# A change to a kernel

A Trainium2 kernel in Tile. Each change is traced through the code before it is run; then its result is given, and at the end why.

## The inputs

From the reference program:

~~~python
D_MODEL = 1024
BATCH = 1
SEQ = 1024
DEPTH = 1
EPS = 1e-6
POOL_WINDOWS = (2, 4, 8, 16)
N_POOL_GROUPS = len(POOL_WINDOWS)
POOL_WIDTH = D_MODEL // 2
POOL_GC = POOL_WIDTH // N_POOL_GROUPS
HEAD_DIM = 64
N_Q_HEADS = (D_MODEL // 2) // HEAD_DIM
N_KV_HEADS = 2
GROUP = N_Q_HEADS // N_KV_HEADS
ATTN_WIDTH = N_Q_HEADS * HEAD_DIM
KV_WIDTH = N_KV_HEADS * HEAD_DIM
WINDOW = 128
BLOCK = 128
NEG_INF = -1e30
ROPE_THETA = 500000.0
ROT_DIM = HEAD_DIM // 4
N_BRANCHES = 2
GATE_WIDTH = N_BRANCHES * D_MODEL
IN_SPLITS = (POOL_WIDTH, POOL_WIDTH + ATTN_WIDTH, POOL_WIDTH + ATTN_WIDTH + KV_WIDTH,
             POOL_WIDTH + ATTN_WIDTH + 2 * KV_WIDTH)
IN_WIDTH = POOL_WIDTH + ATTN_WIDTH + 2 * KV_WIDTH + GATE_WIDTH
D_FF = 4 * D_MODEL
kernel_name = "hybrid_pool_swa_sink_gated_block"
_drawn_inputs = setup_inputs
def setup_inputs(seed: int = 0) -> dict:
    key = jax.random.key(seed)
    ks = jax.random.split(key, 16)
    nrm = jax.random.normal
    f32 = jnp.float32
    def gain(k):
        return 1.0 + 0.1 * nrm(k, (DEPTH, D_MODEL), f32)
    return {
        "x": nrm(ks[0], (BATCH, SEQ, D_MODEL), f32),
        "g_mix_pre": gain(ks[1]),
        "w_in": nrm(ks[2], (DEPTH, D_MODEL, IN_WIDTH), f32) * D_MODEL ** -0.5,
        "b_in": 0.02 * nrm(ks[3], (DEPTH, IN_WIDTH), f32),
        "w_pool": nrm(ks[4], (DEPTH, N_POOL_GROUPS, POOL_GC, POOL_GC), f32) * POOL_GC ** -0.5,
        "pool_scale": 1.0 + 0.1 * nrm(ks[5], (DEPTH, POOL_WIDTH), f32),
        "attn_sinks": 0.5 * nrm(ks[6], (DEPTH, N_Q_HEADS), f32),
        "w_branch_pool": nrm(ks[7], (DEPTH, POOL_WIDTH, D_MODEL), f32) * POOL_WIDTH ** -0.5,
        "w_branch_attn": nrm(ks[8], (DEPTH, ATTN_WIDTH, D_MODEL), f32) * ATTN_WIDTH ** -0.5,
        "w_out": nrm(ks[9], (DEPTH, D_MODEL, D_MODEL), f32) * D_MODEL ** -0.5,
        "g_mix_post": gain(ks[10]),
        "g_mlp_pre": gain(ks[11]),
        "w_up": nrm(ks[12], (DEPTH, D_MODEL, D_FF), f32) * D_MODEL ** -0.5,
        "w_down": nrm(ks[13], (DEPTH, D_FF, D_MODEL), f32) * D_FF ** -0.5,
        "g_mlp_post": gain(ks[14]),
    }
def setup_inputs(seed=0):
    import zlib
    import numpy as np
    out = dict(_drawn_inputs(seed))
    spreads = {}
    factors = {'b_in': 3.3, 'attn_sinks': 8.0}
    for name, (base, spread) in spreads.items():
        noise = np.random.default_rng([zlib.crc32(name.encode()), seed]).standard_normal(out[name].shape)
        drawn = base * np.exp(spread * noise) if base else spread * noise
        out[name] = __import__('jax').numpy.asarray(drawn.astype(out[name].dtype))
    for name, factor in factors.items():
        out[name] = (out[name] * factor).astype(out[name].dtype)
    return out
~~~

## The kernel

This version passes the check below. Parts that the changes do not touch are left out, as marked.

~~~python
import numpy as np
from contextlib import ExitStack
import concourse.bass as bass
import concourse.tile as tile
from concourse import mybir
from concourse._compat import with_exitstack
F32 = mybir.dt.float32
F32R = mybir.dt.float32r
AF = mybir.ActivationFunctionType
ALU = mybir.AluOpType
AX = mybir.AxisListType
P = 128
S = 1024
D = 1024
NT = S // P
NK = D // P
EPS = 1e-6
NEG = -1e30
WINDOWS = (2, 4, 8, 16)
NH = 8
HD = 64
ROT = 16
THETA = 500000.0
F = 4096
NF = F // P
HEAD_ORDER = (0, 4, 1, 5, 2, 6, 3, 7)
PASSES = ((0, 0), (0, 1), (1, 0))
C_ID = 0
C_MASK = C_ID + P
C_COS = C_MASK + 2 * P
C_SIN = C_COS + NT * 8
C_CNT = C_SIN + NT * 8
C_N = C_CNT + 16
V_G = 0
V_BU = V_G + 8
V_BG = V_BU + 4
V_PS = V_BG + 16
V_ONE = V_PS + 4
V_N = V_ONE + 1
@with_exitstack
def block_kernel(ctx: ExitStack, tc, xt, x, consts, vecs, sinks, b_qkv, g_post, g_mlp, g_mlp_post,
                 w_qkv, w_u, w_g, w_pool, w_bp, w_ba, w_o, w_up, w_dn, x1_dram, spill, wbp_dram, f_dram, out):
    nc = tc.nc
    act, dve, pool, pe = nc.scalar, nc.vector, nc.gpsimd, nc.tensor
    cp = ctx.enter_context(tc.tile_pool(name="cp", bufs=1))
    bcp = ctx.enter_context(tc.tile_pool(name="bcp", bufs=2))
    st = ctx.enter_context(tc.tile_pool(name="st", bufs=3))
    wp = ctx.enter_context(tc.tile_pool(name="wp", bufs=6))
# ... lines 49 to 55 stand in the diff
        return f"{s}_{cnt[0]}"
    def stage(shape):
        return st.tile([P] + shape, F32, tag="st", name=nm("st"))
    def wslot(shape):
        return wp.tile([P] + shape, F32R, tag="wh", name=nm("wh"))
    yp_pool = tc.tile_pool(name="yy", bufs=4, side="right")
    yy = yp_pool.__enter__()
    ga_ = ctx.enter_context(tc.tile_pool(name="ga", bufs=6))
    ap_pool = tc.tile_pool(name="ap", bufs=1)
    ap_ = ap_pool.__enter__()
    def at(tag, bufs, shape, dt=F32):
        return ap_.tile([P] + shape, dt, tag=tag, name=nm(tag), bufs=bufs)
    def bank(tag, shape=None):
        return psum["pool"].tile([P] + (shape or [512]), F32, tag=tag, name=nm(tag), bufs=psum["bufs"][tag])
    def small(n=8, tag="sm"):
        return sp.tile([P, n], F32, tag=tag, name=nm(tag))
    def flat(t):
        return t.rearrange("p a b -> p (a b)")
    def f32(ap):
        return ap.bitcast(F32)
    def split(hi, lo, src, eng=dve, first=None):
        if first is None:
            act.copy(hi, src)
        else:
            first.tensor_copy(hi, src)
        eng.tensor_tensor(lo, src, f32(hi), ALU.subtract)
    def rsqrt(out_r, sums, n):
        s = small()
        act.activation(s[:, :n], sums, AF.Sqrt, scale=1.0 / D, bias=eps)
        ms = small()
        dve.tensor_scalar(ms[:, :n], sums, 1.0 / D, EPS, ALU.mult, ALU.add)
        r = small()
        dve.reciprocal(r[:, :n], s[:, :n])
        t = small()
        if n == 1:
            dve.scalar_tensor_tensor(t[:, :1], r[:, :1], r[:, :1], ms[:, :1], ALU.mult, ALU.mult)
        else:
            dve.tensor_tensor(t[:, :n], r[:, :n], r[:, :n], ALU.mult)
            dve.tensor_tensor(t[:, :n], t[:, :n], ms[:, :n], ALU.mult)
        dve.tensor_scalar(t[:, :n], t[:, :n], -0.5, 1.5, ALU.mult, ALU.add)
        dve.tensor_tensor(out_r, r[:, :n], t[:, :n], ALU.mult)
    ROOT_D = D ** -0.5
    def rsqrt_sum(out_r, a, b, n=1):
        s = small()
        ms = small()
        if n == 1:
            act.activation(s[:, :1], a, AF.Sqrt, bias=b)
            dve.tensor_tensor(ms[:, :1], a, b, ALU.add)
        else:
            dve.tensor_tensor(ms[:, :n], a, b, ALU.add)
            act.activation(s[:, :n], ms[:, :n], AF.Sqrt)
        r = small()
        dve.reciprocal(r[:, :n], s[:, :n])
        t = small()
        if n == 1:
            dve.scalar_tensor_tensor(t[:, :1], r[:, :1], r[:, :1], ms[:, :1], ALU.mult, ALU.mult)
        else:
            dve.tensor_tensor(t[:, :n], r[:, :n], r[:, :n], ALU.mult)
            dve.tensor_tensor(t[:, :n], t[:, :n], ms[:, :n], ALU.mult)
        dve.tensor_scalar(t[:, :n], t[:, :n], -0.5, 1.5, ALU.mult, ALU.add)
        dve.tensor_tensor(out_r, r[:, :n], t[:, :n], ALU.mult)
    cst = cp.tile([P, C_N], F32, name="cst")
    vec = cp.tile([P, V_N], F32, name="vec")
    snk = cp.tile([P, NH], F32, name="snk")
    nsnk = cp.tile([P, NH], F32, name="nsnk")
    r1 = cp.tile([P, NT], F32, name="r1")
# ... lines 122 to 143 left out
    def mm_q(n, k, bq):
        for j, (xh, h) in enumerate(PASSES):
# ... lines 146 to 149 left out
    def mm_kv(n, k, joint=False):
        for j, (xh, h) in enumerate(PASSES):
# ... lines 152 to 160 left out
    def scaled(t, xs, gk, th, a, b):
        src = xs[:, th * 512 + a:th * 512 + b]
# ... lines 163 to 166 left out
    def square_row(n):
        t = at(*(("qkv", 3) if n % 2 == 0 else ("s4", 4)), [S])
        nc.sync.dma_start(t, x[n])
        act.activation(t, t, AF.Square, accum_out=ssq[:, n:n + 1])
    for k in range(NK):
        xs = at("s4", 4, [S])
# ... lines 173 to 194 left out
        kv = wkv[-1]
# ... lines 196 to 202 left out
        split(kv[:, 0, k % 2, :], kv[:, 1, k % 2, :], ws[:, 512:])
# ... lines 204 to 216 left out
    for n in range(3, NT):
# ... lines 218 to 222 left out
    khi = at("khi", 1, [S], F32R)
    klo = at("klo", 1, [S], F32R)
# ... lines 225 to 227 left out
    def tf_of(n):
        if n not in tfs:
            tfs[n] = flat(yy.tile([P, 2, 512], F32, tag="y", name=nm("tf"))) if n in (2, 3, 7) else at("qkv", 3, [1024])
# ... lines 231 to 235 left out
    def rotate(n):
        tf = tf_of(n)
        t = tf[:, :768].rearrange("p (h d) -> p h d", d=HD)
# ... lines 239 to 249 left out
    def split_v(src, tag, bufs):
        t = at(tag, bufs, [6, HD], F32R)
        pool.memset(f32(t[:, ::5, :]), 0.0)
        split(t[:, 1::3, :], t[:, 2:4, :], src, pool, pool)
        return flat(t)
    def post_qkv(n):
        tf = tfs.pop(n)
        t = tf[:, :768].rearrange("p (h d) -> p h d", d=HD)
# ... lines 258 to 266 left out
        vf = at("vf", 3, [2, HD])
# ... lines 268 to 270 left out
        if n:
            dv = at("df", 1, [2, HD])
            pool.tensor_tensor(dv, vf, vfs.pop(n - 1), ALU.subtract)
            dvs[n] = split_v(dv, "dv", 3)
    scores = {}
    SCALE = HD ** -0.5
# ... lines 277 to 281 left out
    def score(n, g):
        qt = qts[n]
        k0 = max(n - 1, 0) * P
        nk = 2 * P if n else P
        if g == 0:
            scores[n] = at("s8", 3, [2, 4, P])
        s4 = scores[n][:, :, 2 * g:2 * g + 2, :]
        sb = bank("sc", [2, 2, 256])
        for i in range(2):
            m = 2 * g + i
            for j, (qx, kx) in enumerate(((0, klo), (1, khi), (0, khi))):
                for kv in range(2):
                    r = slice(kv * HD, (kv + 1) * HD)
                    pe.matmul(sb[:, kv, i, :nk], qt[r, qx, m * P:(m + 1) * P], kx[r, k0:k0 + nk],
                              start=j == 0, stop=j == 2)
        act.copy(s4, sb[:, :, :, nk - P:nk])
        prev[n, g] = s4, sb[:, :, :, :P] if n else wide(neg)
    prev, soft = {}, {}
    def score_prev(n, g):
        s4, other = prev.pop((n, g))
        dve.copy_predicated(s4, wide(from_prev), other)
    def softmax_max(n):
        s8 = scores[n].rearrange("p a b k -> p (a b) k")
        nmx, es, den = (sp.tile([P, NH], F32, tag=t, name=nm(t)) for t in ("nmx", "es", "den"))
        dve.tensor_reduce(nmx, s8, AX.X, ALU.max)
        dve.scalar_tensor_tensor(nmx, nmx, -SCALE, nsnk, ALU.mult, ALU.min)
        dve.tensor_tensor(es, snk, nmx, ALU.add)
        soft[n] = s8, nmx, es, den
    def softmax_exp(n, heads):
        s8, nmx, es, den = soft[n]
        if heads[0] == 0:
            act.activation(es, es, AF.Exp)
        for h in heads:
            act.activation(s8[:, h], s8[:, h], AF.Exp, scale=SCALE, bias=nmx[:, h:h + 1], accum_out=den[:, h:h + 1])
    def softmax_scale(n):
        s8, nmx, es, den = soft.pop(n)
        dve.tensor_tensor(den, den, es, ALU.add)
        dve.reciprocal(den, den)
        dve.tensor_tensor(s8, s8, den.unsqueeze(2).broadcast_to([P, NH, P]), ALU.mult)
    probs = {}
    def attend_t(n):
        s8 = scores.pop(n)
        pt = [at("s4", 4, [NH, P], F32R) for _ in range(2)]
        bs = bank("sc", [2, 4, P])
        for kv in range(2):
            for m in range(4):
                pe.transpose(bs[:, kv, m], s8[:, kv, m], ident)
        split(*(flat(t) for t in pt), bs.rearrange("p a b k -> p (a b k)"))
        probs[n] = pt, None
    def attend_own(n):
        if n:
            pt = probs[n][0]
            pc = [at("s4", 4, [NH, P], F32R) for _ in range(2)]
            for t, s in zip(pc, pt):
                dve.tensor_tensor(t, f32(s), own_t.unsqueeze(1).broadcast_to([P, NH, P]), ALU.mult)
            probs[n] = pt, pc
    WINDOW = ((HD, 0), (3 * HD, 4 * HD))
    def attend_v(n):
        pt, pc = probs.pop(n)
        yt = yy.tile([P, 2, 512], F32, tag="y", name=nm("yt"))
        vp = ((vs[n - 1], pt), (dvs[n], pc)) if n else ((vs[0], pt),)
        yb = bank("sc", [2, 512])
        mms = [(kv, v, p, ph) for v, p in vp for ph in range(2) for kv in range(2)]
        for j, (kv, v, p, ph) in enumerate(mms):
            c = WINDOW[kv][ph]
# ... lines 347 to 354 stand in the diff
        nc.sync.dma_start(row.rearrange("(n p) -> p n", p=P), r1)
        nc.sync.dma_start(rb, row.unsqueeze(0).broadcast_to([P, S]))
    def load_w(src, shape):
        ws = stage(shape)
        nc.sync.dma_start(ws, src)
        hi, lo = wslot(shape), wslot(shape)
        split(hi, lo, ws)
        return hi, lo
    def mm_fm(bs, whi, wlo, rhs, nk):
        for k in range(nk):
            for th in range(2):
                for hl in range(2):
                    pe.matmul(bs[th], whi[:, k, :], rhs(k, hl, th), start=k == 0 and hl == 0, stop=False)
            for th in range(2):
                pe.matmul(bs[th], wlo[:, k, :], rhs(k, 0, th), start=False, stop=k == nk - 1)
    def xr(k, hl, th):
        return xs_[k][th][:, hl, :]
    OPERAND = {1: "B11", 2: "B21", 3: "B22", 4: "T4", 5: "T1", 6: "T2", 7: "T3"}
    class Pairs:
        def __init__(self, src, big, result, close_first, close0, close1, close_third):
            self.src, self.big, self.result = src, big, result
            self.close_first, self.close0, self.close1 = close_first, close0, close1
            self.close_third = close_third
            self.chain, self.fifth, self.f1 = {}, {}, {}
            self.X = {n: [None] * 4 for n in OPERAND.values()}
            self.raw, self.w, self.sums, self.f0, self.b1 = {}, {}, {}, {}, {}
        def load(self, f, t=None):
            t = stage([NK, P]) if t is None else t
            nc.sync.dma_start(t, self.src[f])
            self.raw[f] = t
        def operand(self, p, i):
            r0, r1_ = self.raw[2 * p], self.raw.get(2 * p + 1)
            if i in (5, 6, 3):
                if p not in self.sums:
                    self.sums[p] = ga_.tile([P, 2, 4, P], F32, tag="ga", name=nm("ws"))
                    dve.tensor_tensor(self.sums[p][:, 0], r1_[:, :4], r1_[:, 4:], ALU.add)
                src, s2 = self.sums[p][:, 0], self.sums[p][:, 1]
                if i == 6:
                    dve.tensor_tensor(s2, src, r0[:, :4], ALU.subtract)
                    src = s2
                elif i == 3:
                    src = r0[:, 4:]
                    dve.tensor_tensor(src, src, s2, ALU.subtract)
            elif i == 7:
                src = r0[:, :4]
                dve.tensor_tensor(src, r0[:, :4], r1_[:, :4], ALU.subtract)
            else:
                src = r0[:, :4] if i == 1 else r0[:, 4:] if i == 2 else r1_[:, 4:]
            t = self.big([2, 4, P]) if i in (5, 6, 7) and p else wslot([2, 4, P])
            split(t[:, 0], t[:, 1], src)
            self.w[p, i] = t[:, 0], t[:, 1]
        def both(self, p, i, j, src, tile_):
            hi, lo = tile_([2, 4, P]), tile_([2, 4, P])
            split(hi, lo, src)
            self.w[p, i], self.w[p, j] = (hi[:, 0], lo[:, 0]), (hi[:, 1], lo[:, 1])
        def sums56(self, p):
            r0, r1_ = self.raw[2 * p], self.raw[2 * p + 1]
            t = self.sums[p] = ga_.tile([P, 2, 4, P], F32, tag="ga", name=nm("ws"))
            dve.tensor_tensor(t[:, 0], r1_[:, :4], r1_[:, 4:], ALU.add)
            dve.tensor_tensor(t[:, 1], t[:, 0], r0[:, :4], ALU.subtract)
        def sums37(self, p):
            r0, r1_ = self.raw[2 * p], self.raw[2 * p + 1]
            dve.tensor_tensor(r0[:, 4:], r0[:, 4:], self.sums[p][:, 1], ALU.subtract)
            dve.tensor_tensor(r0[:, :4], r0[:, :4], r1_[:, :4], ALU.subtract)
        def split56(self, p, tile_):
            self.both(p, 5, 6, self.sums.pop(p), tile_)
# ... lines 421 to 426 left out
        def mm(self, b, p, i, kts=range(4), after=False):
            w, xo = self.w[p, i], self.X[OPERAND[i]]
            for kt in kts:
                for j, (wh, xh) in enumerate(PASSES):
# ... lines 431 to 441 left out
        def start(self, p, b, src=None):
# ... lines 443 to 457 left out
        def m4(self, p):
            b = self.chain.pop(p)
            self.mm(b, p, 4, after=True)
            self.close_third(2 * p + 1, self.f1.pop(p), b)
        def m3(self, p):
            f0, b = self.f0.pop(p), self.fifth.pop(p)
# ... lines 464 to 467 left out
        def m2(self, p):
            b = self.b1.pop(p)
            self.mm(b, p, 2, after=True)
            self.close_first(self.f0[p][:, :512], b)
        def rest(self, p, f1, b6, b7, b5, done=(), then=None, b4=None):
            f0 = self.f0.pop(p)
# ... lines 474 to 500 left out
    def flush(todo):
        while todo:
            todo.pop(0)()
    def ar(shape):
        return ga_.tile([P] + shape, F32R, tag="ga", name=nm("ar"))
    def half(p, i):
        if i == 1:
            gt.f0[p] = ga_.tile([P, S], F32, tag="ga", name=nm("f0"))
        f, b = gt.f0[p], bank("mm")
        for kt in range(4):
            gt.mm(b, p, i, (kt,))
            if kt == 1:
                for th in range(2):
                    if hurry[0]:
                        due[th].append(lambda th=th: flush(between[th]))
                    else:
                        flush(between[th])
            yield 3 * 0.227
        act.copy(f[:, 512:] if i == 1 else f[:, :512], b)
        if i == 2:
            nc.sync.dma_start(f_spill(p), gt.f0.pop(p))
    def load_wb(gi):
        ws = stage([D])
        nc.sync.dma_start(ws, w_bp[gi])
        def parts():
            hi, lo = wb[gi] = wslot([D]), wslot([D])
            sc = vec[:, V_PS + gi:V_PS + gi + 1]
            act.activation(hi, ws, AF.Identity, scale=sc)
            dve.scalar_tensor_tensor(lo, ws, sc, f32(hi), ALU.mult, ALU.subtract)
        (lazy if gi > 1 else between[0]).append(parts)
    def wb_mm(gi):
        whi, wlo = wb[gi]
        t = ga_.tile([P, D], F32, tag="ga", name=nm("wt"))
        bs = [bank("mm") for _ in range(2)]
        for dj, b in enumerate(bs):
            if dj:
                yield 3 * 0.227
            for j, (ph, w) in enumerate(((0, whi), (1, whi), (0, wlo))):
                pe.matmul(b, wpts[0][:, ph, gi, :], w[:, dj * 512:(dj + 1) * 512], start=j == 0, stop=j == 2)
        for dj, b in enumerate(bs):
            act.copy(t[:, dj * 512:(dj + 1) * 512], b)
        nc.sync.dma_start(wbp_dram[:, :, gi, :].rearrange("m c n -> c m n"), t.rearrange("c (m n) -> c m n", n=P))
        yield 3 * 0.227
    wpts = []
    spilled = (8, 9, 0, 1, 2, 3, 4, 5)
    def f_spill(p):
        return u_dram[2 * p - 16] if p > 7 else z_dram[2 * p]
    def others():
        for n in range(4, NT):
            bq[n] = bank("mm")
            for k in range(NK):
                mm_q(n, k, bq[n])
                if n == NT - 1 and k == 3:
                    flush(between[0])
                    flush(between[1])
                if k == NK - 1:
                    pre_q(n)
                yield 3 * 0.227
            if n == 5:
                gt.load(2 * spilled[0])
                between[0].append(lambda: gt.operand(spilled[0], 1))
            bkv[n] = bank("mm", [1, 256])
            for k in range(NK):
                mm_kv(n, k)
                if k == NK - 1:
                    pre_kv(n)
                    rotate(n)
                yield 3 * 0.12
        gt.load(2 * spilled[1])
        steps = [(p, i) for p in spilled + (6, 7) for i in (1, 2)]
        for j, (p, i) in enumerate(steps[:16]):
            if j == 0:
                between[0].append(lambda: gt.operand(*steps[1]))
                between[0].append(lambda: gt.operand(*steps[2]))
            between[0].append(lambda j=j: gt.operand(*steps[j + 3]))
            if i == 1:
                gt.load(2 * steps[j + 4][0])
            gi = 3 - j // 4
            if j in (0, 4, 9, 13):
                load_wb(gi)
            yield from half(p, i)
            if j % 4 == 3:
                flush(lazy)
                yield from wb_mm(gi)
    stream = others()
    owed = [0.0]
    def fill(t):
        owed[0] += t
        while owed[0] > 0:
            c = next(stream, None)
            if c is None:
                owed[0] = 0.0
                return
            owed[0] -= c
    chains = {}
# ... lines 596 to 613 stand in the diff
        nc.sync.dma_start(u, u_dram[gi])
    def pool_diff(gi):
        w, (src, step), u = WINDOWS[gi], chains.pop(gi), pool_raw[gi]
        dve.scalar_tensor_tensor(u[:, w - 1:], src[:, w - 1:], 1.0 / w, u[:, w - 1:], ALU.mult, ALU.subtract)
        dve.tensor_tensor(src[:, :w - 1], src[:, :w - 1], cst[:, C_CNT:C_CNT + w - 1], ALU.mult)
        dve.tensor_tensor(u[:, :w - 1], src[:, :w - 1], u[:, :w - 1], ALU.subtract)
    def pool_split(gi):
        ysp[gi] = [flat(yp_tile([2, 512])) for _ in range(2)]
        split(*ysp[gi], pool_raw.pop(gi))
    def gate_first(f, b):
        act.copy(f, b)
    def gate_close(m, f):
        gate_finish(m, f)
    def gate_finish(m, f):
        dve.tensor_tensor(f, f, rb, ALU.mult)
        if m >= 16:
            chains[m - 16] = f, 0
        else:
            gate_sigmoid(m, f)
    def gate_sigmoid(m, f):
        act.activation(f, f, AF.Sigmoid, bias=vec[:, V_BG + m:V_BG + m + 1])
        nc.scalar.dma_start(z_dram[m], f)
    def gate_close_third(m, f, b):
        act.copy(f[:, :512], b)
        gate_close(m, f)
    def gate_result():
        return flat(yy.tile([P, 2, 512], F32, tag="y", name=nm("z")))
    gt = Pairs([w_g[i] for i in range(16)] + [w_u[i] for i in range(4)], ar, gate_result, gate_first, gate_close,
               gate_close, gate_close_third)
    raw_x = {}
    def load_x(kt, place):
        for k in (kt, 4 + kt):
            t = place()
            nc.sync.dma_start(t, xt[k])
            raw_x.setdefault(kt, []).append(t)
    def scale_gate(kt):
        a = raw_x[kt][0]
        act.activation(a, a, AF.Identity, scale=vec[:, V_G + kt:V_G + kt + 1])
    def sum_gate(kt):
        gb = vec[:, V_G + 4 + kt:V_G + 5 + kt]
        a0, a1, b0, b1 = (t[:, th * 512:(th + 1) * 512] for t in raw_x[kt] for th in range(2))
        dve.tensor_tensor(a0, a1, a0, ALU.subtract)
        dve.scalar_tensor_tensor(a1, b1, gb, a1, ALU.mult, ALU.subtract)
        dve.scalar_tensor_tensor(b1, b1, gb, a0, ALU.mult, ALU.subtract)
        dve.scalar_tensor_tensor(b0, b0, gb, b1, ALU.mult, ALU.subtract)
    def split_gate(kt, place):
        for names, src in zip((("T1", "T3"), ("T4", "T2")), raw_x.pop(kt)):
            hi, lo = place(), place()
            split(flat(hi), flat(lo), src)
            for i, n in enumerate(names):
                gt.X[n][kt] = hi[:, i, :], lo[:, i, :]
    for kt in range(4):
        for n, (k, th) in (("B11", (kt, 0)), ("B21", (4 + kt, 0)), ("B22", (4 + kt, 1))):
            gt.X[n][kt] = xs_[k][th]
    LOW, HIGH = range(4), range(4, 8)
    with tc.manual_schedule(engines={mybir.EngineType.PE, mybir.EngineType.DVE, mybir.EngineType.Activation}):
        rsqrt(r1, ssq[:, :NT], NT)
        make_rb()
        act.activation(warm, r1[:, :1], AF.Exp)
        for n in range(4):
            pre_kv(n)
        pre_q(0)
# ... lines 676 to 685 left out
        score_all(0)
        score_prev(0, 0)
        score_prev(0, 1)
        softmax_max(0)
        fill(1.7)
        post_qkv(1)
        fill(0.7)
        softmax_exp(0, range(3))
        fill(2.5)
        score_all(1)
        softmax_exp(0, range(3, 8))
        score_prev(1, 0)
        score_prev(1, 1)
        fill(0.7)
        softmax_scale(0)
        post_qkv(2)
        softmax_max(1)
        wps = stage([4, P])
        nc.sync.dma_start(wps, w_pool)
        wpt = yy.tile([P, 2, 4, P], F32R, tag="y", name="wpt")
        split(wpt[:, 0], wpt[:, 1], wps)
        wpts.append(wpt)
        fill(3.7)
        for n in range(NT):
            attend_t(n)
            attend_own(n)
            flush(due[0])
            if n + 1 < NT:
                early = 1.0 if n > 2 else 0.0
                softmax_exp(n + 1, range(4))
                fill(early)
                softmax_exp(n + 1, range(4, 8))
                softmax_scale(n + 1)
                flush(lazy)
                fill((5.0 if n == 1 else 4.4) - early)
                hurry[0] = True
                fill(1.4)
                hurry[0] = False
            else:
                fill(4.0)
                split_gate(0, lambda: xp.tile([P, 2, 512], F32R, tag="x", name=nm("T")))
            if n == 6:
                scale_gate(0)
                sum_gate(0)
            attend_v(n)
            flush(due[0])
            flush(due[1])
            hurry[0] = n < NT - 3
            fill(1.2 if n < NT - 1 else 0.0)
            hurry[0] = False
            if n + 2 < NT:
                score_all(n + 2)
                score_prev(n + 2, 0)
                score_prev(n + 2, 1)
            flush(due[1])
            fill({5: 2.0, 6: 2.6, 7: 0.0}.get(n, 0.6))
            if n + 3 < NT:
                post_qkv(n + 3)
            if n == 4:
                load_x(0, lambda: at("qkv", 3, [S]))
                gt.load(16, at("qkv", 3, [NK, P]))
            if n == 6:
# ... lines 748 to 753 stand in the diff
        flush(between[0])
# ... lines 755 to 760 stand in the diff
                                                reuse_waits="tile"))
    psum["bufs"] = {"at": 4, "mm": 4}
    gp_pool = tc.tile_pool(name="gp", bufs=17, reuse_waits="tile")
    gp = gp_pool.__enter__()
    def g32(shape):
        return gp.tile([P] + shape, F32, tag="g", name=nm("g"))
    def gr(shape):
        return gp.tile([P] + shape, F32R, tag="g", name=nm("gr"))
    def g_place():
        return g32([S])
    def load_f0(p):
        f = gt.f0[p] = ga_.tile([P, S], F32, tag="ga", name=nm("f0")) if 1 <= p <= 7 else g32([S])
        nc.sync.dma_start(f, f_spill(p))
        if p not in (6, 7):
            nc.gpsimd.dma_start(f[:, :512], f_spill(p)[:, 512:], accum_op=ALU.add)
    def xp_tile(shape):
        return xp.tile([P] + shape, F32R, tag="x", name=nm("wx"))
    def load_pair_of(p):
        gt.load(2 * p)
        gt.load(2 * p + 1, xp.tile([P, NK, P], F32, tag="x", name=nm("r1")) if p < 6 and p % 2 == 0 else g32([NK, P]))
    with tc.manual_schedule(engines={mybir.EngineType.PE, mybir.EngineType.DVE, mybir.EngineType.Activation,
                                     mybir.EngineType.SP}):
        gt.load(19, g32([NK, P]))
        load_x(1, lambda: flat(yy.tile([P, 2, 512], F32, tag="y", name=nm("xr"))))
        load_x(2, g_place)
        gt.m1(6, bank("mm"), ga_.tile([P, S], F32, tag="ga", name=nm("f0")))
        gt.split37(8, wslot)
        gt.m1(7, bank("mm"), ga_.tile([P, S], F32, tag="ga", name=nm("f0")))
        gt.split56(8, wslot)
        gt.sums56(9)
        gt.sums37(9)
        for p in (6, 7):
            gt.m2(p)
            nc.sync.dma_start(f_spill(p), gt.f0.pop(p))
            if p == 6:
                gt.split37(9, ar)
        gt.split56(9, ar)
        gt.operand(8, 4)
        scale_gate(1)
        held = g32([2, 512])
        b3 = {p: bank("at") for p in (8, 9)}
        gt.mm(b3[8], 8, 3)
        sum_gate(1)
        act.copy(held[:, 0, :], b3[8])
        gt.operand(9, 4)
        gt.mm(b3[9], 9, 3)
        act.copy(held[:, 1, :], b3[9])
        split_gate(1, lambda: gr([2, 512]))
        load_x(3, lambda: flat(yy.tile([P, 2, 512], F32, tag="y", name=nm("xr"))))
        scale_gate(2)
        act.activation(warm, r1[:, :1], AF.Sigmoid)
        late_banks = {(p, i): bank(t) for p, i, t in ((8, 6, "mm"), (8, 7, "mm"), (8, 5, "at"), (8, 4, "at"),
                                                      (9, 6, "mm"), (9, 7, "mm"), (9, 5, "at"), (9, 4, "at"))}
        load_f0(8)
        load_f0(9)
        for kt in range(4):
            for (p, i), b in late_banks.items():
                gt.mm(b, p, i, (kt,))
            if kt < 2:
                sum_gate(kt + 2)
                split_gate(kt + 2, lambda: gr([2, 512]))
            if kt == 0:
                scale_gate(3)
                load_pair_of(0)
                load_f0(0)
            if kt == 1:
                gt.sums56(0)
                gt.sums37(0)
                gt.split56(0, xp_tile)
                gt.split37(0, xp_tile)
    f1s = {}
    def early_sums(p):
        f1 = f1s[p] = gate_result()
        u2, v7 = gt.f0[p][:, 512:], f1[:, :512]
        b6, b7, b5, b4 = (late_banks[p, i] for i in (6, 7, 5, 4))
        dve.tensor_tensor(u2, u2, b6, ALU.add)
        if p == 8:
            gt.start(0, bank("mm"))
        dve.tensor_tensor(v7, u2, b7, ALU.add)
        dve.tensor_tensor(f1[:, 512:], v7, b5, ALU.add)
        dve.tensor_tensor(u2, u2, b5, ALU.add)
        dve.tensor_tensor(v7, v7, b4, ALU.add)
    def early_third(p):
        f0 = gt.f0[p]
        dve.tensor_tensor(f0[:, 512:], f0[:, 512:], held[:, p - 8, :], ALU.add)
        gate_close(2 * p, gt.f0.pop(p))
    asp = [[None, None], [None, None]]
# ... lines 848 to 859 stand in the diff
        asp[th][kh] = (hi, lo)
    def attn_lo(th, kh):
        hi, lo = asp[th][kh]
        dve.tensor_tensor(lo, f32(lo), f32(hi), ALU.subtract)
    ORDER = ((0, 0), (1, 0), (0, 1), (1, 1))
    STARTS, STEPS = {1: 1, 2: 3, 3: 0, 4: 2}, {2: (1,), 3: (1, 3), 4: (3, 0), 5: (3, 2), 6: (3, 2)}
    ysp = {}
    MANUAL = {mybir.EngineType.PE, mybir.EngineType.DVE, mybir.EngineType.Activation,
              mybir.EngineType.Pool}
    V, U = slice(512, 1024), slice(0, 512)
    with tc.manual_schedule(engines=MANUAL):
        load_f0(1)
        load_pair_of(1)
        early_sums(8)
        gt.sums56(1)
        gt.sums37(1)
        gt.mm(gt.chain[0], 0, 6, after=True)
        act.copy(gt.f0[0][:, V], gt.chain[0])
        gt.split56(1, xp_tile)
        gt.m5(0, bank("at"))
        early_sums(9)
        gt.operand(0, 4)
        gt.start(1, bank("mm"))
        gt.mm(gt.chain[0], 0, 7, after=True)
        gt.split37(1, wslot)
        gate_finish(17, f1s.pop(8))
        for p in range(1, 7):
            load_f0(p + 1)
            load_pair_of(p + 1)
            if p == 6:
                for o in ORDER:
                    attn_load(*o)
            chain_steps(STEPS.get(p, ()))
            b, c, e = gt.chain[p - 1], gt.chain[p], gt.fifth.pop(p - 1)
            f0, f1 = gt.f0.pop(p - 1), gate_result()
            act.copy(f1[:, V], b)
            dve.tensor_tensor(f1[:, V], f1[:, V], e, ALU.add)
            gt.mm(c, p, 6, after=True)
            gt.sums56(p + 1)
            gt.sums37(p + 1)
            act.copy(gt.f0[p][:, V], c)
            if p in STARTS:
                chain_start(STARTS[p])
            gt.split56(p + 1, xp_tile if p < 6 else ar)
            gt.mm(b, p - 1, 4, after=True)
            act.copy(f1[:, U], b)
            dve.tensor_tensor(f1, f1, rb, ALU.mult)
            gt.operand(p, 4)
            gt.mm(e, p - 1, 3, after=True)
            if p < 6:
                gt.start(p + 1, bank("mm"))
            dve.tensor_tensor(f0[:, V], f0[:, V], e, ALU.add)
            gate_sigmoid(2 * p - 1, f1)
            dve.tensor_tensor(f0, f0, rb, ALU.mult)
            gt.split37(p + 1, wslot)
            gate_sigmoid(2 * p - 2, f0)
            gt.m5(p, bank("at"))
            gt.mm(c, p, 7, after=True)
            if p == 1:
                gate_finish(19, f1s.pop(9))
            if p in (2, 3):
                early_third(p + 6)
    def gate_load(m):
        t = g32([S])
        nc.sync.dma_start(t, z_dram[m])
# ... lines 925 to 932 left out
    def ba_split(m):
        ba_w[m] = wslot([4, P]), wslot([4, P])
        split(*ba_w[m], ba_raw.pop(m))
    def ba_mul(m):
        z = ba_gate.pop(m)
        for th, b in enumerate(ba_bs.pop(m)):
            sl = slice(th * 512, (th + 1) * 512)
            dve.tensor_tensor(z[:, sl], z[:, sl], b, ALU.mult)
        za.append(z)
    with tc.manual_schedule(engines=MANUAL):
        c, e, f0 = gt.chain.pop(6), gt.fifth.pop(6), gt.f0.pop(6)
        f1, g0, g1 = gate_result(), gt.f0.pop(7), gate_result()
# ... lines 945 to 950 left out
        gt.mm(c, 6, 4, after=True)
# ... lines 952 to 955 left out
        gt.mm(e, 6, 3, after=True)
# ... lines 957 to 971 left out
        gt.mm(b7, 7, 4, after=True)
# ... lines 973 to 977 left out
        gt.mm(b5, 7, 3, after=True)
# ... lines 979 to 985 left out
        for m in range(8):
# ... lines 987 to 989 left out
            mm_fm(ba_bs[m], *ba_w[m], lambda k, hl, th: asp[th][k // 2][hl][:, k % 2, :], 4)
# ... lines 991 to 1012 left out
        act.activation(dst, src, AF.Identity, scale=-1.0)
# ... lines 1014 to 1036 left out
    def wo_split(name, c, src, tile_):
        hi, lo = tile_(name + "h"), tile_(name + "l")
        split(hi, lo, flat(src))
# ... lines 1040 to 1047 left out
    def wo_add(t, name, c):
        h, j = {"B11": (0, 0), "B12": (0, 1), "B21": (1, 0), "B22": (1, 1)}[name]
        nc.gpsimd.dma_start(t, wo_rows(c, h, j), accum_op=ALU.add)
    def wo_early(name):
        return yy.tile([P, D], F32R, tag="y", name=nm(name))
# ... lines 1053 to 1059 left out
    def bp_split(m):
        w_of[m] = wslot([4, P]), wslot([4, P])
        split(*w_of[m], wraw_of.pop(m))
    def bp_mul(m):
        zp = gate_of.pop(m)
        for th in range(2):
            sl = slice(th * 512, (th + 1) * 512)
            dve.tensor_tensor(zp[:, sl], zp[:, sl], bs_of[m][th], ALU.mult)
# ... lines 1068 to 1070 left out
    with tc.manual_schedule(engines=MANUAL):
# ... lines 1072 to 1078 left out
        for m in range(8):
# ... lines 1080 to 1084 left out
            mm_fm(bs_of[m], *w_of[m], lambda k, hl, th: ysp[k][hl][:, th * 512:(th + 1) * 512], 4)
# ... lines 1086 to 1116 left out
    def halves(t):
        return t[:, :512], t[:, 512:]
    hs = [None] * NT
    ct, sq2 = [None] * NT, [None] * NT
    def wo_mm(bs, a, w, after=False):
        for t in range(4):
            for k in range(4):
                for j, (ah, wh) in enumerate(PASSES):
# ... lines 1125 to 1127 left out
    osq = sp.tile([P, 2, NT], F32, tag="osq", name="osq", bufs=1)
    nsq = sp.tile([P, NT], F32, tag="nsq", name="nsq", bufs=1)
    orr = sp.tile([P, NT], F32, tag="orr", name="orr", bufs=1)
    ort = sp.tile([P, 7, NT], F32, tag="ort", name="ort", bufs=1)
# ... lines 1132 to 1147 left out
    def load_res(n):
        xres[n] = g32([D])
# ... lines 1150 to 1152 left out
    def out_add(n):
        dve.scalar_tensor_tensor(ct[n], xres.pop(n), r1[:, n:n + 1], ct[n], ALU.mult, ALU.add)
# ... lines 1155 to 1157 left out
    def tr_block(th, k):
        b = bank("at", [4, P])
        for i in range(4):
            pe.transpose(b[:, i, :], hs[4 * th + i][:, k * P:(k + 1) * P], ident)
        return flat(b)
    def build_first(kt, h):
        if h == 0:
            raw[kt] = g32([2, 512])
# ... lines 1166 to 1189 left out
    def both_splits(n1, n2, kt, src):
        hi, lo = (yy.tile([P, 2, 512], F32R, tag="y", name=nm(n1)) if kt == 0 else
                  fp.tile([P, 2, 512], F32R, tag="T", name=nm(n1)) for _ in range(2))
        split(flat(hi), flat(lo), flat(src))
        for i, n in enumerate((n1, n2)):
# ... lines 1195 to 1200 left out
    def up_close0(m, f):
        act.activation(f[:, 512:], f[:, 512:], AF.Relu)
        act.activation(f, f, AF.Square)
        def store():
            g = f_odd.pop(m + 1)
            t = g32([2, 512])
            s4 = (g32([S]) if m < 2 * NF0 else bcp.tile([P, S], F32, tag="bc", name=nm("s4")))[:, :512]
# ... lines 1208 to 1218 left out
    def flush():
        while stores:
            stores.pop()()
# ... lines 1222 to 1234 left out
    up = Pairs(w_up, up_big, lambda: g32([S]), up_close_first, up_close0, up_close1, up_close_third)
    X = up.X
    with tc.manual_schedule(engines=MANUAL):
# ... lines 1238 to 1283 left out
        for t in wo_mm(bm, "S2", "Q2"):
            u = ct[4 + t]
            dve.tensor_tensor(u[:, :512], u[:, :512], bm[t], ALU.subtract)
            nc.gpsimd.dma_start(u[:, 512:], u[:, :512], accum_op=ALU.add)
# ... lines 1288 to 1360 left out
    def m1_late(p):
        up.m1(p, bank("mm"), bcp.tile([P, S], F32, tag="bc", name=nm("f0")) if p < 6 else None)
# ... lines 1363 to 1417 left out
    def load_pair(p):
        up.load(2 * p)
        up.load(2 * p + 1, g32([NK, P]))
    load_pair(1)
    up.rest(0, ga_.tile([P, S], F32, tag="ga", name="f1_first"), b6, b7, bank("at"), done=(6, 7),
            b4=bank("mm"))
    for p in range(1, NP):
# ... lines 1425 to 1428 left out
        if p == NP - 1:
            for s_, (ft, wt) in ((0, (stage([2, 512]), stage([2, 512]))), (1, (stage([2, 512]), g32([2, 512]))),
                                 (2, (g32([2, 512]), g32([2, 512])))):
# ... lines 1432 to 1457 left out
        stores.pop(0)()
        if last:
            up.rest(p, g32([S]), b6, bank("mm"), bank("at"), done=(6,))
            stores.pop(0)()
# ... lines 1462 to 1465 left out
        up.m7(p, g32([S]))
# ... lines 1467 to 1479 left out
    sq = sp.tile([P, 2, NT], F32, tag="fsq", name="fsq", bufs=1)
    rr = sp.tile([P, NT], F32, tag="frr", name="frr", bufs=1)
# ... lines 1482 to 1528 left out
    def down_mm(i, s_, bs, after, order, last=(NS - 1, 1)):
        for s2, k2, t in order:
            fo, wo_ = opers[i, s2]
            for j, (fh, wh) in enumerate(PASSES):
# ... lines 1533 to 1543 left out
    def read_x1(n, t):
        nc.sync.dma_start(flat(t), x1_dram[n])
        with tc.issue_after(squared[-1].ins):
            act.activation(flat(t), flat(t), AF.Identity, scale=ort[:, 4, n:n + 1])
# ... lines 1548 to 1550 left out
    def square_x1(n):
        t = flat(raw_tile())
# ... lines 1553 to 1562 left out
    def fin_out(n, hv):
        if n not in xf:
            read_x1(n, stage([2, 512]))
        for dj in (1, 0):
            o = xf[n][:, dj, :]
            dve.scalar_tensor_tensor(o, hv[dj][n % 4], rr[:, n:n + 1], o, ALU.mult, ALU.add)
            (nc.scalar if dj and n == NT - 1 else nc.sync).dma_start(out[n][:, dj * 512:(dj + 1) * 512], o)
    def last_tile(i, n, b, order):
# ... lines 1571 to 1573 left out
        for h, o in ((0, b[:, :256]), (1, b2)):
            c = slice(h * 256, (h + 1) * 256)
            for s2, k2, _ in order:
                fo, wo_ = opers[i, s2]
                for j, (fh, wh) in enumerate(PASSES):
# ... lines 1579 to 1594 left out
        xo = flat(xf[n])
# ... lines 1596 to 1609 left out
    for j, (i, s_) in enumerate(steps):
# ... lines 1611 to 1666 left out
            scaled_eps()
        if i == 7:
            add_eps(slice(4, NT), 1)
            for n in range(4, NT):
                load_x1(n)
        if i == 6:
            add_eps(slice(0, 4), 1)
            rsqrt_sum(rr[:, 0:4], sq[:, 0, 0:4], sq[:, 1, 0:4], 4)
    rpool.__exit__(None, None, None)
def _layout(inputs):
    a = {k: np.asarray(v) for k, v in inputs.items()}
    f = np.float32
    c = np.ascontiguousarray
    w_in, b_in = a["w_in"][0], a["b_in"][0]
    q = w_in[:, 512:1024].reshape(D, NH, HD)[:, HEAD_ORDER, :].reshape(D, 512)
    bq = b_in[512:1024].reshape(NH, HD)[list(HEAD_ORDER)].reshape(512)
    def fm(w, nm_):
        kk = w.shape[0] // P
        return c(w.reshape(kk, P, nm_, P).transpose(2, 1, 0, 3))
    x = a["x"][0]
    consts = np.zeros((P, C_N), f)
    consts[:, C_ID:C_ID + P] = np.eye(P, dtype=f)
    consts[:, C_MASK:C_MASK + P] = np.triu(np.ones((P, P), f), 1)
    consts[:, C_MASK + P:C_MASK + 2 * P] = np.triu(np.ones((P, P), f))
    inv = f(THETA) ** (-np.arange(0, ROT, 2, dtype=f) / f(ROT))
    ang = np.arange(S, dtype=f)[:, None] * inv[None, :].astype(f)
    for col, t in ((C_COS, np.cos(ang)), (C_SIN, np.sin(ang))):
        consts[:, col:col + NT * 8] = t.reshape(NT, P, 8).transpose(1, 0, 2).reshape(P, NT * 8)
    consts[:, C_CNT:C_CNT + 16] = (f(1.0) / np.arange(1, 17, dtype=f))[None, :]
    vecs = np.concatenate([
        a["g_mix_pre"][0].reshape(8, P).T,
        b_in[:512].reshape(4, P).T,
        b_in[1280:].reshape(16, P).T,
        a["pool_scale"][0].reshape(4, P).T,
        np.ones((P, 1), f),
    ], axis=1)
    return [
        ("xt", c(x.T).reshape(NK, P, S)),
        ("x", x.reshape(NT, P, D)),
        ("consts", consts),
        ("vecs", c(vecs)),
        ("sinks", c(a["attn_sinks"][0])),
        ("b_qkv", c(np.concatenate([bq, b_in[1024:1280]]))),
        ("g_post", a["g_mix_post"][0]),
        ("g_mlp", a["g_mlp_pre"][0]),
        ("g_mlp_post", a["g_mlp_post"][0]),
        ("w_qkv", c(np.concatenate([q, w_in[:, 1024:1280]], axis=1)).reshape(NK, P, 768)),
        ("w_u", fm(w_in[:, :512], 4)),
        ("w_g", fm(w_in[:, 1280:], 16)),
        ("w_pool", c(a["w_pool"][0].transpose(2, 0, 1))),
        ("w_bp", a["w_branch_pool"][0].reshape(4, P, D)),
        ("w_ba", fm(a["w_branch_attn"][0].reshape(NH, HD, D)[list(HEAD_ORDER)].reshape(512, D), 8)),
        ("w_o", a["w_out"][0].reshape(NK, P, D)),
        ("w_up", fm(a["w_up"][0], NF)),
        ("w_dn", a["w_down"][0].reshape(NF, P, D)),
    ]
def kernel(**inputs):
    import concourse.bacc as bacc
    from concourse.bass_utils import run_bass_kernel_spmd
    nc = bacc.Bacc("TRN2", target_bir_lowering=False, num_devices=1, dynamic_dma_scratch_size=1024)
    arrays, args = {}, []
    for name, arr in _layout(inputs):
# ... lines 1729 to 1735 stand in the diff
    with tile.TileContext(nc) as tc:
        block_kernel(tc, *args, x1, spill, wbp, fd, out)
    r = run_bass_kernel_spmd(nc, [arrays], core_ids=[0])
    return r.results[0]["out_0_dram"].reshape(1, S, D)
~~~

## The check

Each version is built for the chip and then run in the instruction-level simulator with its race detector on. The run must end, and the outputs must be finite and agree with the reference within bounds. A version can fail by a data race, a semaphore race, a deadlock, NaN or inf, wrong values, a read of memory that it has not written, or a refusal by the build. The simulator fills memory that was never written with NaN and refuses most reads of bytes that still belong to an earlier tile. Tile gives a tile its slot at its first write; tiles of one tag take their slots in the order in which the code first writes them, while other ready work may be reordered; a deadlock over slots is found when the kernel is built.

## Change 1, to the kernel above

~~~diff
--- before.py
+++ after.py
@@ -49,7 +49,7 @@
     sp = ctx.enter_context(tc.tile_pool(name="sp", bufs=3))
     psa_pool = tc.tile_pool(name="psa", bufs=1, space=bass.MemoryType.PSUM)
     psum = {"pool": psa_pool.__enter__(), "bufs": {"sc": 2, "mm": 4}}
-    z_dram, y_dram, u_dram, s_dram = (spill[i:j] for i, j in ((0, 16), (16, 24), (24, 28), (28, 32)))
+    z_dram, y_dram, u_dram = (spill[i:j] for i, j in ((0, 16), (16, 20), (20, 24)))
     cnt = [0]
     def nm(s):
         cnt[0] += 1
@@ -347,8 +347,17 @@
             pe.matmul(yb[:, kv], v[:, c:c + P], p[ph][:, 4 * kv:4 * kv + 4].rearrange("p i q -> p (i q)"),
                       start=j < 2, stop=j >= len(mms) - 2)
         act.copy(flat(yt), flat(yb))
-        nc.sync.dma_start(y_dram[:, :, n * P:(n + 1) * P].rearrange("c p q -> p c q"),
-                          flat(yt).rearrange("p (c q) -> p c q", q=P))
+        for kv in range(2):
+            attend_store(nc.sync, n, yt, kv, kv)
+        halves[n] = yt
+    halves = {}
+    def attend_store(q, n, yt, kv, h, **how):
+        q.dma_start(y_dram[:, kv * HD:(kv + 1) * HD, n * P:(n + 1) * P].rearrange("m p q -> p m q"),
+                    yt[h * HD:(h + 1) * HD, kv, :].rearrange("p (m q) -> p m q", q=P), **how)
+    def attend_sum(n):
+        yt = halves.pop(n)
+        for kv in range(2):
+            attend_store(nc.gpsimd, n, yt, kv, 1 - kv, accum_op=ALU.add)
     rb = bcp.tile([P, 1024], F32, tag="bc", name="rb_all")
     def make_rb():
         row = z_dram[0][0]
@@ -596,18 +605,15 @@
     def chain_start(gi):
         f = chains[gi][0]
         act.activation(f, f, AF.Identity, bias=vec[:, V_BU + gi:V_BU + gi + 1])
-        nc.scalar.dma_start(u_dram[gi], f)
+        nc.sync.dma_start(u_dram[gi], f)
         chains[gi] = f, 1
     def chain_steps(gis):
         for gi in gis:
             f, step = chains[gi]
-            if step > 1:
-                nc.gpsimd.dma_start(s_dram[gi], f)
-        for gi in gis:
-            f, step = chains[gi]
-            src = (u_dram if step == 1 else s_dram)[gi]
-            nc.gpsimd.dma_start(f[:, step:], src[:, :S - step], accum_op=ALU.add)
-            chains[gi] = f, 2 * step
+            t = gate_result() if gi % 2 else g32([S])
+            dve.tensor_tensor(t[:, step:], f[:, step:], f[:, :S - step], ALU.add)
+            dve.tensor_copy(t[:, :step], f[:, :step])
+            chains[gi] = t, 2 * step
     pool_raw = {}
     def pool_load(gi):
         u = pool_raw[gi] = yy.tile([P, S], F32, tag="y", name=nm("d"))
@@ -748,6 +754,8 @@
                 gt.load(17, yy.tile([P, NK, P], F32, tag="y", name="r17"))
             if n + 2 < NT:
                 softmax_max(n + 2)
+            if n:
+                attend_sum(n - 1)
         gt.sums56(8)
         gt.sums37(8)
         fill(1e3)
@@ -755,6 +763,7 @@
         flush(between[1])
         gt.operand(7, 2)
         gt.load(18)
+        attend_sum(NT - 1)
     ap_pool.__exit__(None, None, None)
     psa_pool.__exit__(None, None, None)
     psum["pool"] = ctx.enter_context(tc.tile_pool(name="ps", bufs=4, space=bass.MemoryType.PSUM,
@@ -848,12 +857,7 @@
     attn_raw = {}
     def attn_load(th, kh):
         t = attn_raw[th, kh] = xp.tile([P, 2, 512], F32R, tag="x", name=nm("yalo"))
-        for i, q in enumerate((nc.sync, nc.gpsimd)):
-            for kv in range(2):
-                src = y_dram[4 * kv + 2 * kh:4 * kv + 2 * kh + 2, :, th * 512:(th + 1) * 512]
-                r = (kv + i) % 2 * HD
-                q.dma_start(f32(t)[kv * HD:(kv + 1) * HD], src[:, r:r + HD].rearrange("m p q -> p m q"),
-                            **({"accum_op": ALU.add} if i else {}))
+        nc.sync.dma_start(f32(t), y_dram[2 * kh:2 * kh + 2, :, th * 512:(th + 1) * 512].rearrange("m p q -> p m q"))
     def attn_hi(th, kh):
         hi, lo = xp.tile([P, 2, 512], F32R, tag="x", name=nm("yahi")), attn_raw[th, kh]
         act.copy(hi, f32(lo))
@@ -1729,7 +1733,7 @@
         arrays[f"in_{name}_dram"] = np.ascontiguousarray(arr)
         args.append(nc.dram_tensor(f"in_{name}_dram", arr.shape, F32, kind="ExternalInput").ap())
     x1 = nc.dram_tensor("x1_dram", (NT, P, D), F32, kind="Internal").ap()
-    spill = nc.dram_tensor("spill_dram", (32, P, S), F32, kind="Internal").ap()
+    spill = nc.dram_tensor("spill_dram", (24, P, S), F32, kind="Internal").ap()
     wbp = nc.dram_tensor("wbp_dram", (8, P, 4, P), F32, kind="Internal").ap()
     fd = nc.dram_tensor("f_dram", (NF // 2, P, 7, 512), F32, kind="Internal").ap()
     out = nc.dram_tensor("out_0_dram", (NT, P, D), F32, kind="ExternalOutput").ap()
~~~

### Trace

1. The diff, hunk by hunk.
   - Setup: `spill` planes become z 0..15, y 16..19, u 20..23, and `s_dram` goes.
   - `attend_v`: one store of `yt` becomes two 64-partition stores on `nc.sync`. `halves[n]` keeps `yt` (pool `yy`, tag "y", 4 slots). `attend_sum` adds the other halves from `nc.gpsimd` with `accum_op`.
   - `chain_start`: its store moves from the scalar queue to sync.
   - `chain_steps`: DMA accumulates become a DVE add and a DVE copy into a fresh "y" slot (odd gi) or "g" slot (even gi, 17 slots).
   - Loop: `attend_sum(n - 1)` when n > 0, then `attend_sum(NT - 1)` after `gt.load(18)`.
   - `attn_load`: four DMAs become one.
   - DRAM: `spill` shrinks from 32 to 24 planes.

2. Planes. `f_spill(p)` gives `u_dram[0]` for p=8, `u_dram[2]` for p=9, and `z_dram[2p]` up to index 14. `u_dram[gi]` has gi 0..3, and the highest plane is 23 of 24. `attn_load` reaches `y_dram[2:4]` at most. No printed line still uses `s_dram`. In bounds.

3. Which rows of `yt` belong together? `split_v` puts hi of kv0 and kv1 in 64-wide columns 1 and 4 (`t[:, 1::3]`), lo in 2 and 3, and zeros in 0 and 5. `WINDOW` for kv=0 starts at 64, then at 0: rows 0..63 get hi·p_hi, and rows 64..127 get lo·p_hi + hi·p_lo. For kv=1 it starts at 192, then 256: rows 0..63 get lo·p_hi + hi·p_lo, and rows 64..127 get hi·p_hi. The answer is the sum of both halves. The change stores h=kv first (the large part) and adds h=1-kv. Both go to `y_dram[:, kv*HD:(kv+1)*HD, n*P:(n+1)*P]`. Each half is named exactly once.

4. Shapes. The destination after the rearrange is (64, 4, 128). The source `yt[h*64:(h+1)*64, kv, :]` is (64, 512), seen as (64, 4, 128), m outer. The matmul writes 4 heads of 128 queries in that order. Plane m then holds kv0 in rows 0..63 and kv1 in rows 64..127, which matches `HEAD_ORDER` 0,4,1,5. `attn_load` reads planes 2kh and 2kh+1 into `[P, 2, 512]`, and the consumer takes `asp[th][k // 2][hl][:, k % 2, :]`, so k = 2kh + i. The old load built the same tile from two sums, so the values agree to fp32 rounding.

5. Is an accumulating DMA legal with DRAM as destination and SBUF as source? The Trainium skill's DMA page ties accumulate to the GpSimd queue, which is used. It describes the read-modify-write in HBM as well as SBUF. Its danger is another access of the same bytes in flight. The plain stores and the accumulate overlap in `y_dram`, as do the accumulate and the later `attn_load`. Tile records RAW, WAR and WAW on these accesses and emits the semaphore waits, across queues too. The two accumulates of one n touch disjoint rows, and different n disjoint columns. No element repeats inside one destination. `yt` is F32 and `y_dram` is F32, so there is no cast.

6. Descriptors: 64 rows times 4 runs is 256 per accumulate, about 16 per DMA engine. The old accumulate in `attn_load` had 64 × 2 = 128. The Trainium skill gives no figure for this scratch setting. At 16 bytes each, 1024 bytes hold 64 descriptors, so 16 do not look large. A small doubt remains.

7. Does holding `yt` longer deadlock "y"? Long-lived beside it: `wpt` (until the last `wb_mm`), tf2 and tf3 early, tf7, and r17.
   - n=0: tf3, wpt, yt0 = 3. tf3 ends at `post_qkv(3)`.
   - n=1: wpt, tf7, yt0, yt1 = 4, then `attend_sum(0)`.
   - n=2..4: tf7, from the stream, is still live. At `attend_v(4)`: wpt, tf7, yt3, yt4 = 4. yt2 was given up by `attend_sum(2)` at the end of n=3. tf7 ends at `post_qkv(7)` in n=4.
   - n=6: wpt, yt5, yt6, then r17 by `gt.load(17, ...)`, coded ahead of `attend_sum(5)`: exactly 4. yt4 was released by code at the end of n=5.
   - n=7: yt7 needs the slot of yt5, whose `attend_sum(5)` is coded earlier and waits only on stores already coded. wpt, r17, yt6, yt7 = 4.
   Every needed release lies earlier in code order, so these waits end.

8. After the loop, `attend_sum(7)` precedes `load_x(1)`, which wants two "y" slots. By then r17 is done after `gt.sums37(8)` and wpt after the drained stream. SP is in code order there, but the accumulate sits on the Pool queue and needs only the earlier stores. Closed by `attend_sum(NT - 1)` standing before the pools change.

9. Name clash: `halves = {}` shares a scope with the later `def halves(t)`. The dictionary is last used in `attend_sum(NT - 1)`, long before the `def` runs. Python closures read the current binding, so both uses see what they need.

10. Chain arithmetic. `t[:, step:] = f[:, step:] + f[:, :S - step]` and `t[:, :step] = f[:, :step]`. Every column of `t` is written and no output overlaps an input, so the two-port hazard does not arise. For gi=3, steps 1,2,4,8 fall at p=3,4,5,6, giving window 16. gi=1 gets p=2,3, window 4. gi=0 gets p=4, window 2. gi=2 has p=5,6 here; its third step must be in lines left out, as before. Each start precedes its first step: gi=1 at p=1, gi=3 at p=2, gi=0 at p=3, gi=2 at p=4.

11. `chain_start` stores `f` to `u_dram[gi]` on sync. The next step reads `f` and writes another tile, so no write races that store, and the old slot's release includes the DMA as a reader. `pool_load` reads `u_dram[gi]` as a tracked RAW. The spilled f0 in `u_dram[0]` and `[2]` was read by `load_f0(8)` and `load_f0(9)` before those starts.

12. "y" slots in the p loop: chains 1 and 3 come from `gate_result` in `early_sums`. At p=2: chain1, chain3, the draining f1 of p=1, and the new tile = 4. At p=3 the new chain 1 makes 4, and chain 3's copy takes the slot of the old chain 1 or of p=2's f1; both have their last reader earlier. p=4..6 repeat this with one new tile. Fits.

13. "g" slots, 17: `split_gate` for kt 1..3 leaves 12 operand tiles.
   - Before p=1: 12 + held + f0 of 8, 9, 0 + r1 of pair 1 = 17, unchanged by the diff.
   - p=4: 12 + chain0 + chain2 + r1 of pair 5 + new = 16; held ended at p=3, f0(0) at p=1.
   - p=5: 12 + two chains + r1 of pairs 5 and 6 + new = 17. Pair 5 is still needed by `gt.operand(5, 4)`.
   - p=6: 12 + two chains + r1 of pairs 6 and 7 + new = 17. The old chain 2 was read last at p=5.
   Is an eighteenth wanted? `load_f0(p + 1)` uses `ga_` for 1..7, and attention raws use `xp`. It fits exactly.

14. The third step of gi=2 and the first `gate_load` calls stand in omitted lines, so their overlap cannot be counted. With pair 6 gone, 12 + two chains + r1 of pair 7 + new = 16 leaves one spare.

15. DVE legality: add and copy of F32 in SBUF, all 128 partitions, same start quadrant, so no hang condition. Removed blocks took only DMAs whose semaphores Tile generated itself.

16. Weighing: no certain fault found. The riskiest new access is the late accumulate out of `yt` into `y_dram`, closed by Tile's dependency from the sync stores and by `attend_sum(n - 1)` coming before `attend_v(n + 1)`. The remaining risk is a slot deadlock in "g", full at p=5 and p=6, around the unseen third step. The forecast is a pass.

Verdict before the run: it passes the check (chance of passing: 80 in 100).

### Result

The version passed the check.

## Why change 1 passed

A near version deadlocked:

~~~text
DeadlockException: Deadlock detected!
Tile st_499_3099 (needed by I-3100, InstDMACopy from kernel.py::936) is waiting for a slot of tag 'st' of pool 'st' (bufs=3); all of that tag's slots are held by st_458_2810, st_472_2913, st_497_3095.
Tile z_462_2820 (needed by I-2821, InstTensorCopy from kernel.py::899) is waiting for a slot of tag 'y' of pool 'yy' (bufs=4); all of that tag's slots are held by z_432_2601, z_447_2712, z_460_2814, z_461_2817.
If the tiles on a line above must be live at the same time, raise bufs= for their tag or give some of them another tag.
  line 1740, in kernel: with tile.TileContext(nc) as tc:
~~~

From that version to this one:

~~~diff
--- before.py
+++ after.py
@@ -611,5 +611,5 @@
         for gi in gis:
             f, step = chains[gi]
-            t = gate_result()
+            t = gate_result() if gi % 2 else g32([S])
             dve.tensor_tensor(t[:, step:], f[:, step:], f[:, :S - step], ALU.add)
             dve.tensor_copy(t[:, :step], f[:, :step])
~~~

The tightest place is tag "y", with four slots, in the loop over p. The deciding line is `t = gate_result() if gi % 2 else g32([S])`. The near version drew every tile of `chain_steps` from `gate_result()`, so its steps put all four chains in "y".

Its message names z_462 as waiting, and the blamed line recounts to `act.copy(f1[:, V], b)`. Counting `nm` calls back from it, the likely pass is p=5. There z_460 and z_461 are the new tiles of chains 3 and 2. z_447 is chain 0, finished at p=4, and z_432 is chain 1, finished at p=3. The finished tiles must live until `pool_diff`, and chains 2 and 3 are still being stepped, so nothing frees a slot for `f1`. The wait on tag "st" in the same message likely follows from this one; its blamed line is left out.

In the passing version, "y" keeps only chains 1 and 3. At p=5 that is chain 1, the old chain 3, the new chain 3 and one `f1`, and the old chain 3 frees its slot once it has been added and copied.

Chains 0 and 2 go to "g". By the printed lines it is exactly full there at p=5: 12 operand tiles, two chains, r1 of pairs 5 and 6, and the new tile make 17. The rule is the message's own: tiles live together need that many slots.

The trace in hindsight. Steps 12 and 13 decided it: step 12 keeps two chains in "y", and step 13 counts "g" to 17, which recounts correctly.

Step 8 is false: "r17 is done after `gt.sums37(8)`". `gt.operand(8, 4)` later reads `r1_[:, 4:]`, which is raw tile 17. The "y" count there still fits: r17, the draining yt7 and two tiles for `load_x(1)` make 4.

Step 12 passes over p=4 to p=6 in a sentence without naming `f1`, the tile that starved in the near version.

The pass settles the doubts of step 6 (descriptors) and step 14 (third step of gi=2, in left-out lines) for the build and simulator only; a chip was not run. Step 5 rested on Tile's tracking of DRAM accesses, and the race detector found nothing there.

To carry over. When in-place DMA steps become steps into fresh tiles, list for each pool tag which finished results stay live until their last reader, and add the other tiles of that tag, such as `f1`, in the fullest loop pass.
